# Start of the kernel: activation loads moved to the sync queue, first-norm reciprocal pulled forward, and one weight residual moved from the vector engine to gpsimd

A Trainium2 kernel in raw Bass, reviewed for correctness before it was run.

## The reference

~~~python
import math
import jax, jax.numpy as jnp
from jax import lax
import numpy as np
D_MODEL = 1024
BATCH = 1
SEQ = 256
DEPTH = 1
DEC_BATCH = 8
DEC_SEQ = 4
PAST_LEN = 2048
PAGE_SIZE = 128
HG_HEADS = 4
HG_DK = 128
HG_DV = 128
HG_WIDTH_K = HG_HEADS * HG_DK
HG_WIDTH_V = HG_HEADS * HG_DV
HG_CHUNK = 64
AT_HEADS = 8
AT_DH = 64
AT_WIDTH = AT_HEADS * AT_DH
MOBA_BLOCK = 256
MOBA_TOPK = 3
Q_BLOCK = 128
ROPE_THETA = 10000.0
D_FF = -(-8 * D_MODEL // (3 * 256)) * 256
EPS = 1e-6
IN_SIZES = (HG_WIDTH_K, HG_WIDTH_K, HG_WIDTH_V, HG_WIDTH_V, AT_WIDTH, AT_WIDTH, AT_WIDTH, D_MODEL, D_MODEL)
IN_COLS = sum(IN_SIZES)
kernel_name = "hybrid_hgrn2_moba_decoder_step"
def rmsnorm(x, w):
    xf = x.astype(jnp.float32)
    y = xf * lax.rsqrt(jnp.mean(xf * xf, axis=-1, keepdims=True) + EPS)
    return (y * w.astype(jnp.float32)).astype(x.dtype)
def rope(x, pos):
    half = x.shape[-1] // 2
    inv = ROPE_THETA ** (-jnp.arange(half, dtype=jnp.float32) / half)
    ang = pos.astype(jnp.float32)[:, None] * inv[None, :]
    cos = jnp.cos(ang)[None, :, None, :]
    sin = jnp.sin(ang)[None, :, None, :]
    xf = x.astype(jnp.float32)
    x1, x2 = xf[..., :half], xf[..., half:]
    return jnp.concatenate([x1 * cos - x2 * sin, x2 * cos + x1 * sin], axis=-1).astype(x.dtype)
def hgrn2_recurrence(q, k, v, logf, s0, chunk):
    B, T, H, _ = q.shape
    n = T // chunk
    def to_chunks(a):
        return a.astype(jnp.float32).reshape(B, n, chunk, H, a.shape[-1]).transpose(1, 0, 3, 2, 4)
    qc, kc, vc, gc = to_chunks(q), to_chunks(k), to_chunks(v), to_chunks(logf)
    causal = jnp.tril(jnp.ones((chunk, chunk), dtype=bool))[None, None, :, :, None]
    def step(S, inp):
        qi, ki, vi, gi = inp
        b = jnp.cumsum(gi, axis=2)
        o_inter = jnp.einsum('bhtd,bhde->bhte', qi * jnp.exp(b), S)
        diff = b[:, :, :, None, :] - b[:, :, None, :, :]
        decay = jnp.exp(jnp.where(causal, diff, -jnp.inf))
        a = jnp.einsum('bhtd,bhsd,bhtsd->bhts', qi, ki, decay)
        o = o_inter + jnp.einsum('bhts,bhse->bhte', a, vi)
        b_last = b[:, :, -1, :]
        S_new = jnp.exp(b_last)[..., None] * S + jnp.einsum('bhsd,bhse->bhde', ki * jnp.exp(b_last[:, :, None, :] - b), vi)
        return S_new, o
    S, o = lax.scan(step, s0.astype(jnp.float32), (qc, kc, vc, gc))
    o = o.transpose(1, 0, 3, 2, 4).reshape(B, T, H, v.shape[-1])
    return o, S
def moba_attend(q, k, v, q_pos):
    B, L, H, dh = k.shape
    nb = -(-L // MOBA_BLOCK)
    pad = nb * MOBA_BLOCK - L
    def blocks(a):
        if pad:
            a = jnp.pad(a, ((0, 0), (0, pad), (0, 0), (0, 0)))
        return a.reshape(B, nb, MOBA_BLOCK, H, dh)
    kb, vb = blocks(k), blocks(v)
    kmean = jnp.mean(kb.astype(jnp.float32), axis=2)
    ksel = max(1, min(MOBA_TOPK, nb - 1))
    scale = dh ** -0.5
    gather_sel = jax.vmap(jax.vmap(lambda a_bh, s_bh: a_bh[s_bh], in_axes=(2, 0)), in_axes=(0, 0))
    def chunk_fn(args):
        qc, pc = args
        Qc = qc.shape[1]
        qh = qc.astype(jnp.float32).transpose(0, 2, 1, 3) * scale
        own = pc // MOBA_BLOCK
        gate = jnp.einsum('bhqd,bnhd->bhqn', qh, kmean)
        past_ok = jnp.arange(nb)[None, :] < own[:, None]
        gate = jnp.where(past_ok[None, None], gate, -jnp.inf)
        _, sel = lax.top_k(gate, ksel)
        sel_ok = sel < own[None, None, :, None]
        k_sel = gather_sel(kb, sel).astype(jnp.float32)
        v_sel = gather_sel(vb, sel).astype(jnp.float32)
        k_own = kb[:, own].astype(jnp.float32)
        v_own = vb[:, own].astype(jnp.float32)
        s_sel = jnp.einsum('bhqd,bhqkld->bhqkl', qh, k_sel)
        s_sel = jnp.where(sel_ok[..., None], s_sel, -jnp.inf).reshape(B, H, Qc, ksel * MOBA_BLOCK)
        kpos_own = own[:, None] * MOBA_BLOCK + jnp.arange(MOBA_BLOCK)[None, :]
        s_own = jnp.einsum('bhqd,bqlhd->bhql', qh, k_own)
        s_own = jnp.where((kpos_own <= pc[:, None])[None, None], s_own, -jnp.inf)
        p = jax.nn.softmax(jnp.concatenate([s_sel, s_own], axis=-1), axis=-1)
        p_sel = p[..., :ksel * MOBA_BLOCK].reshape(B, H, Qc, ksel, MOBA_BLOCK)
        p_own = p[..., ksel * MOBA_BLOCK:]
        o = jnp.einsum('bhqkl,bhqkld->bhqd', p_sel, v_sel) + jnp.einsum('bhql,bqlhd->bhqd', p_own, v_own)
        return o.transpose(0, 2, 1, 3).astype(qc.dtype)
    Tq = q.shape[1]
    if Tq > Q_BLOCK and Tq % Q_BLOCK == 0:
        nq = Tq // Q_BLOCK
        qs = q.reshape(B, nq, Q_BLOCK, H, dh).transpose(1, 0, 2, 3, 4)
        ps = q_pos.reshape(nq, Q_BLOCK)
        o = lax.map(chunk_fn, (qs, ps))
        return o.transpose(1, 0, 2, 3, 4).reshape(B, Tq, H, dh)
    return chunk_fn((q, q_pos))
def hybrid_layer(x, c, pos0, s0, k_past, v_past, lb, w_ada, b_ada, g_pre1, g_post1, w_in, g_onorm,
                 w_proj_a, w_proj_b, w_out, g_pre2, g_post2, w_gu, w_down):
    B, T, _ = x.shape
    mod = jnp.dot(jax.nn.silu(c), w_ada) + b_ada
    sh1, sc1, gt1, sh2, sc2, gt2 = [m[:, None, :] for m in jnp.split(mod, 6, axis=-1)]
    h = rmsnorm(x, g_pre1) * (1.0 + sc1) + sh1
    proj = jnp.dot(h, w_in)
    splits = np.cumsum(IN_SIZES)[:-1].tolist()
    hq, hf, hi, hg, aq, ak, av, ua, ub = jnp.split(proj, splits, axis=-1)
    f = lb + (1.0 - lb) * jax.nn.sigmoid(hf.astype(jnp.float32))
    logf = jnp.log(f)
    kin = 1.0 - f
    chunk = HG_CHUNK if T % HG_CHUNK == 0 else T
    o_a, s_new = hgrn2_recurrence(hq.reshape(B, T, HG_HEADS, HG_DK), kin.reshape(B, T, HG_HEADS, HG_DK),
                                  hi.reshape(B, T, HG_HEADS, HG_DV), logf.reshape(B, T, HG_HEADS, HG_DK), s0, chunk)
    o_a = rmsnorm(o_a, g_onorm) * jax.nn.silu(hg.reshape(B, T, HG_HEADS, HG_DV).astype(jnp.float32))
    o_a = o_a.reshape(B, T, HG_WIDTH_V).astype(x.dtype)
    pos = pos0 + jnp.arange(T, dtype=jnp.int32)
    q = rope(aq.reshape(B, T, AT_HEADS, AT_DH), pos)
    k = rope(ak.reshape(B, T, AT_HEADS, AT_DH), pos)
    v = av.reshape(B, T, AT_HEADS, AT_DH)
    k_all = jnp.concatenate([k_past.astype(k.dtype), k], axis=1)
    v_all = jnp.concatenate([v_past.astype(v.dtype), v], axis=1)
    o_b = moba_attend(q, k_all, v_all, pos).reshape(B, T, AT_WIDTH)
    merged = jax.nn.sigmoid(ua) * jnp.dot(o_a, w_proj_a) + jax.nn.sigmoid(ub) * jnp.dot(o_b, w_proj_b)
    x = x + gt1 * rmsnorm(jnp.dot(merged, w_out), g_post1)
    h = rmsnorm(x, g_pre2) * (1.0 + sc2) + sh2
    g_, u_ = jnp.split(jnp.dot(h, w_gu), 2, axis=-1)
    x = x + gt2 * rmsnorm(jnp.dot(jax.nn.silu(g_) * u_, w_down), g_post2)
    return x, s_new, k, v
def setup_inputs(seed: int = 0) -> dict:
    key = jax.random.key(seed)
    ks = jax.random.split(key, 24)
    f32 = jnp.float32
    n_pages = PAST_LEN // PAGE_SIZE
    n_pool = (5 * DEC_BATCH * n_pages + 3) // 4
    def nrm(k, shape, scale):
        return jax.random.normal(k, shape, f32) * scale
    def gain(k, shape):
        return 1.0 + 0.02 * jax.random.normal(k, shape, f32)
    page_table = jax.random.permutation(ks[7], n_pool)[:DEC_BATCH * n_pages].reshape(DEC_BATCH, n_pages).astype(jnp.int32)
    return {
        "x_prompt": nrm(ks[0], (BATCH, SEQ, D_MODEL), 1.0),
        "x_sample": nrm(ks[1], (DEC_BATCH, DEC_SEQ, D_MODEL), 1.0),
        "c_prompt": nrm(ks[2], (BATCH, D_MODEL), 1.0),
        "c_sample": nrm(ks[3], (DEC_BATCH, D_MODEL), 1.0),
        "state_hgrn": nrm(ks[4], (DEPTH, DEC_BATCH, HG_HEADS, HG_DK, HG_DV), 0.5),
        "cache_k": nrm(ks[5], (DEPTH, n_pool, PAGE_SIZE, AT_HEADS, AT_DH), 1.0),
        "cache_v": nrm(ks[6], (DEPTH, n_pool, PAGE_SIZE, AT_HEADS, AT_DH), 1.0),
        "page_table": page_table,
        "hg_lb": nrm(ks[8], (DEPTH + 1, HG_WIDTH_K), 1.0),
        "w_ada": nrm(ks[9], (DEPTH, D_MODEL, 6 * D_MODEL), 0.5 * D_MODEL ** -0.5),
        "b_ada": nrm(ks[10], (DEPTH, 6 * D_MODEL), 0.01),
        "g_pre1": gain(ks[11], (DEPTH, D_MODEL)),
        "g_post1": gain(ks[12], (DEPTH, D_MODEL)),
        "w_in": nrm(ks[13], (DEPTH, D_MODEL, IN_COLS), D_MODEL ** -0.5),
        "g_onorm": gain(ks[14], (DEPTH, HG_DV)),
        "w_proj_a": nrm(ks[15], (DEPTH, HG_WIDTH_V, D_MODEL), HG_WIDTH_V ** -0.5),
        "w_proj_b": nrm(ks[16], (DEPTH, AT_WIDTH, D_MODEL), AT_WIDTH ** -0.5),
        "w_out": nrm(ks[17], (DEPTH, D_MODEL, D_MODEL), D_MODEL ** -0.5),
        "g_pre2": gain(ks[18], (DEPTH, D_MODEL)),
        "g_post2": gain(ks[19], (DEPTH, D_MODEL)),
        "w_gu": nrm(ks[20], (DEPTH, D_MODEL, 2 * D_FF), D_MODEL ** -0.5),
        "w_down": nrm(ks[21], (DEPTH, D_FF, D_MODEL), D_FF ** -0.5),
    }
def reference(x_prompt, x_sample, c_prompt, c_sample, state_hgrn, cache_k, cache_v, page_table, hg_lb,
              w_ada, b_ada, g_pre1, g_post1, w_in, g_onorm, w_proj_a, w_proj_b, w_out, g_pre2, g_post2,
              w_gu, w_down):
    bp = x_prompt.shape[0]
    bs = x_sample.shape[0]
    n_pages = page_table.shape[1]
    lb_all = jnp.cumsum(jax.nn.softmax(hg_lb.astype(jnp.float32), axis=0), axis=0)
    xp, xs = x_prompt, x_sample
    sp_l, ss_l, kp_l, vp_l, ks_l, vs_l = [], [], [], [], [], []
    for l in range(DEPTH):
        w = (w_ada[l], b_ada[l], g_pre1[l], g_post1[l], w_in[l], g_onorm[l], w_proj_a[l], w_proj_b[l],
             w_out[l], g_pre2[l], g_post2[l], w_gu[l], w_down[l])
        s0 = jnp.zeros((bp, HG_HEADS, HG_DK, HG_DV), jnp.float32)
        empty = jnp.zeros((bp, 0, AT_HEADS, AT_DH), xp.dtype)
        xp, sp, kp, vp = hybrid_layer(xp, c_prompt, 0, s0, empty, empty, lb_all[l], *w)
        k_past = cache_k[l][page_table].reshape(bs, n_pages * PAGE_SIZE, AT_HEADS, AT_DH)
        v_past = cache_v[l][page_table].reshape(bs, n_pages * PAGE_SIZE, AT_HEADS, AT_DH)
        xs, ss, ksn, vsn = hybrid_layer(xs, c_sample, PAST_LEN, state_hgrn[l], k_past, v_past, lb_all[l], *w)
        sp_l.append(sp.astype(state_hgrn.dtype))
        ss_l.append(ss.astype(state_hgrn.dtype))
        kp_l.append(kp.astype(cache_k.dtype))
        vp_l.append(vp.astype(cache_v.dtype))
        ks_l.append(ksn.astype(cache_k.dtype))
        vs_l.append(vsn.astype(cache_v.dtype))
    return (xp, xs, jnp.stack(sp_l), jnp.stack(ss_l), jnp.stack(kp_l), jnp.stack(vp_l), jnp.stack(ks_l), jnp.stack(vs_l))
_drawn_inputs = setup_inputs
def setup_inputs(seed=0):
    import zlib
    import numpy as np
    out = dict(_drawn_inputs(seed))
    spreads = {}
    factors = {'g_pre1': 2.971, 'g_post1': 8.0, 'g_onorm': 8.0, 'g_pre2': 22.618, 'g_post2': 31.822}
    for name, (base, spread) in spreads.items():
        noise = np.random.default_rng([zlib.crc32(name.encode()), seed]).standard_normal(out[name].shape)
        drawn = base * np.exp(spread * noise) if base else spread * noise
        out[name] = __import__('jax').numpy.asarray(drawn.astype(out[name].dtype))
    for name, factor in factors.items():
        out[name] = (out[name] * factor).astype(out[name].dtype)
    return out
~~~

## The kernel before

This version passed the check below.

Parts that the change does not touch are left out, as marked.

~~~python
from contextlib import ExitStack
import numpy as np
import concourse.bass as bass
from concourse import mybir
F32 = mybir.dt.float32
F32R = mybir.dt.float32r
I32 = mybir.dt.int32
U8 = mybir.dt.uint8
ALU = mybir.AluOpType
ACT = mybir.ActivationFunctionType
AX = mybir.AxisListType.X
P = 128
D = 1024
DT = D // P
TP = 256
NSEQ, TS = 8, 4
TSA = NSEQ * TS
T = TP + TSA
CC = 1 + NSEQ
HH, DK = 4, 128
AH, DH = 8, 64
PAIRS = AH // 2
PAST, PAGE = 2048, 128
NPG = PAST // PAGE
MB = 256
NB = PAST // MB
TOPK = 3
DFF = 2816
EPS = 1e-6
NEG = -1.0e30
INW = 5632
PT_ = INW // P
HQ, HF, HI, HG, AQ, AK, AV, UA, UB = 0, 4, 8, 12, 16, 20, 24, 28, 36
NSLOT = 4
BK = 4
BC = 512
KEYS = PAST + 32
SW = KEYS // 4 + 24
SW = 17 * 32
WQ = 17 * P
LEVELS = [64, 32, 16, 8, 4, 2, 1]
R_ADA, R_PRE1, R_POST1, R_PRE2, R_POST2, R_LB, R_ON, R_ALL = 0, 48, 56, 64, 72, 80, 88, 89
def constants():
# ... lines 44 to 58 left out
    pos = np.concatenate([np.arange(TP), np.tile(PAST + np.arange(TS), NSEQ)]).astype(np.float32)
# ... lines 60 to 66 left out
    c["carry"] = np.tile(start, (P, 1))
# ... lines 68 to 75 left out
    c["tie"] = np.tile(tie.reshape(1, -1), (P, 1))
    c["ownhead"] = (p[:, None] % 32 // TS == np.arange(AH)[None, :]).astype(float)
    c["sumheads"] = ((p[:, None] // 32 == np.arange(16)[None, :] // TS) & (p[:, None] % TS == np.arange(16)[None, :] % TS)).astype(float)
    c["seq"] = (p[:, None] // TS == np.arange(NSEQ)[None, :]).astype(float)
    at, n = {}, 0
    c["pad"] = np.zeros((P, -sum(v.shape[1] for v in c.values()) % 8))
# ... lines 82 to 85 left out
def level_masks():
    s, t = np.arange(P)[:, None], np.arange(P)[None, :]
    lv = [(s // (2 * m) == t // (2 * m)) & (s % (2 * m) < m) & (t % (2 * m) >= m) for m in LEVELS]
    return np.stack(lv + [s == t], 1).astype(np.int32)
def build(nc, inp, out):
    _, at = constants()
    NCONST = max(e for _, e in at.values())
    FIRST = at["eps"][1]
    base = (nc.sbuf_base + 31) // 32 * 32
    place = {}
    def sb(name, shape, dt=F32, over=None, off=0):
        nonlocal base
        size = int(np.prod(shape[1:])) * (1 if dt == U8 else 4)
        if over is None:
            o = base
            base += (size + 31) // 32 * 32
# ... lines 102 to 112 left out
    modT = sb("modT", [P, 48, CC])
    gain = sb("gain", [P, DT, CC])
    cst = sb("cst", [P, DT, 2 * CC], F32R)
    cs = sb("cs", [P, DT, CC])
    lbt = sb("lbt", [P, 6, HH])
    rs = sb("rs", [P, T])
    xT = sb("xT", [P, DT, T])
    stat = sb("stat", [P, 400])
    nmx = sb("nmx", [P, 2, 2])
# ... lines 122 to 133 left out
    TB = T * 4
    w_hi = sb("w_hi", [P, 2, BK, BC], F32R, "split_area")
    w_lo = sb("w_lo", [P, 2, BK, BC], F32R, "split_area", 2 * BK * BC * 4)
    KT = sb("KT", [P, 2, 4, 512], F32, "split_area")
    proj = sb("proj", [P, PT_, T], F32, "proj_area")
    xtok = sb("xtok", [P, 3, D], F32, "proj_area")
    prow = sb("prow", [P, P], F32, "proj_area", 3 * D * 4)
    crow = sb("crow", [CC, D], F32, "proj_area", 3 * D * 4 + P * 4)
    h_hi = sb("h_hi", [P, DT, T], F32R, "a_area")
    h_lo = sb("h_lo", [P, DT, T], F32R, "a_area", DT * TB)
    h32 = sb("h32", [P, DT, T], F32, "s_area")
    sq = sb("sq", [P, DT, T], F32, "s_area", DT * TB)
    arow = sb("arow", [2 * CC, BC], F32, "w_area")
# ... lines 147 to 152 left out
    S = sb("S", [P, NSEQ, SW], F32, "s_area")
# ... lines 154 to 182 left out
    ps = nc.alloc_psum_tensor("ps", [P, 8, 512], F32)
    made = {}
    def sem(name):
        if name not in made:
            made[name] = nc.alloc_semaphore(name)
# ... lines 188 to 193 left out
    ident, ones, fold = C("ident"), C("ones"), C("fold")
    pools = {k: inp[k] for k in ("cache_k", "cache_v")}
    AQK = PAIRS
    NA = 46
    SAMP = slice(TP, T)
    YB = (0, 2, 5)
    A_ORDER = [("ada", g) for g in range(4)] + [("in", 0)]
    for i in range(7):
        A_ORDER += [("ada", 4 + i), ("in", 1 + i)]
    A_ORDER += [("ada", 11), ("in", 8), ("in", 9), ("in", 10)]
    KV_SLOT = [(NA + j) % NSLOT for j in range(4)]
    B0 = NA + 64
    def w_src(name, row, col, rows=BK * P, width=BC):
        return inp[name][0, bass.ds(row, rows), bass.ds(col, width)].rearrange("(k p) n -> p k n", p=P)
    def slot4(s):
        return ring[:, s, :].rearrange("p (k n) -> p k n", n=BC)
    def load_pages(queue, pool, b, j, which, landed):
        for q in which:
            pg = queue.value_load(pgt[0:1, bass.ds(b * NPG + (4 * j + q), 1)], min_val=0, max_val=pools[pool].shape[1] - 1)
            queue.dma_start(ring[:, KV_SLOT[j], q * 512:(q + 1) * 512], pools[pool][0, bass.ds(pg, 1), :, :].rearrange("o p n -> p (o n)"))\
                .then_inc(sem(f"{landed}{j}"), 16)
    block = nc.Block()
    with block:
        @block.sync
        def _(sp):
            sp.dma_start(crow[0:1, :], inp["c_prompt"]).then_inc(sem("c_landed"), 16)
            sp.dma_start(crow[1:CC, :], inp["c_sample"]).then_inc(sem("c_landed"), 16)
            n = 0
            for kind, g in A_ORDER[:5]:
                for k in range(2):
                    if n >= NSLOT:
                        sp.wait_ge(sem("lo_split"), 2 * (n - NSLOT + 1))
                    sp.dma_start(slot4(n % NSLOT), w_src("w_" + kind, k * BK * P, g * BC)).then_inc(sem(f"w_landed{n % NSLOT}"), 16)
                    n += 1
            with sp.Fori(0, 7) as i:
                for j, (kind, g0, k) in enumerate([("ada", 4, 0), ("ada", 4, 1), ("in", 1, 0), ("in", 1, 1)]):
                    s = (n + j) % NSLOT
                    sp.wait_ge(sem("lo_split"), i * 8 + 2 * (n + j - NSLOT + 1))
                    sp.dma_start(slot4(s), w_src("w_" + kind, k * BK * P, (i + g0) * BC)).then_inc(sem(f"w_landed{s}"), 16)
            n += 28
            for kind, g in A_ORDER[19:]:
                for k in range(2):
                    sp.wait_ge(sem("lo_split"), 2 * (n - NSLOT + 1))
                    sp.dma_start(slot4(n % NSLOT), w_src("w_" + kind, k * BK * P, g * BC)).then_inc(sem(f"w_landed{n % NSLOT}"), 16)
                    n += 1
            assert n == NA
            sp.wait_ge(sem("table_landed"), 16)
            for j in range(4):
                sp.wait_ge(sem("lo_split"), 2 * (NA - NSLOT + j + 1))
                load_pages(sp, "cache_k", 0, j, range(3), "k_landed")
            with sp.Fori(1, NSEQ) as b:
                for j in range(4):
# ... lines 246 to 251 left out
            for g in range(4):
                sp.dma_start(S0[:, 2 * g:2 * g + 2], inp["state_hgrn"][0, 2 * g:2 * g + 2].rearrange("b h d e -> d b h e")).then_inc(sem("s0_landed"), 16)
            with sp.Fori(1, NSEQ) as b:
                for j in range(4):
# ... lines 256 to 258 left out
            for cg in range(2):
                for name in ("w_proj_a", "w_proj_b"):
                    sp.wait_ge(sem("value_slots"), n - NSLOT - (NA + 32) + 1)
                    sp.dma_start(slot4(n % NSLOT), w_src(name, 0, cg * BC)).then_inc(sem(f"w_landed{n % NSLOT}"), 16)
                    n += 1
            for cg in range(2):
                for k in range(2):
                    sp.wait_ge(sem("lo_split"), 2 * (n - NSLOT - 64 + 1))
                    sp.dma_start(slot4(n % NSLOT), w_src("w_out", k * BK * P, cg * BC)).then_inc(sem(f"w_landed{n % NSLOT}"), 16)
                    n += 1
            def load_gu(n_of, s, g, k):
                sp.wait_ge(sem("lo_split"), n_of * 2)
                for half in range(2):
                    sp.dma_start(slot4(s)[:, :, half * 256:(half + 1) * 256], w_src("w_gu", k * BK * P, half * DFF + g * 256, width=256))\
                        .then_inc(sem(f"gu_landed{s}"), 16)
            for k in range(2):
# ... lines 275 to 280 left out
            for cg in range(2):
                for c in range(6):
                    rows = min(BK, DFF // P - BK * c)
                    sp.wait_ge(sem("lo_split"), 2 * (n - NSLOT - 64 + 1))
                    sp.dma_start(slot4(n % NSLOT)[:, 0:rows, :], w_src("w_down", c * BK * P, cg * BC, rows=rows * P))\
                        .then_inc(sem(f"w_landed{n % NSLOT}"), 16)
                    n += 1
            for half in range(2):
                c = slice(half * 512, half * 512 + 512)
                for tt in (0, 2, 1):
                    sp.wait_ge(sem("y_tok1" if tt == 1 else "y_tok02"), half + 1 if tt == 1 else 2 * half + 1 + tt // 2)
                    if tt < 2:
                        sp.dma_start(out["y_prompt"][0, tt * P:(tt + 1) * P, c], ytok[:, tt, c]).then_inc(sem("y_stored"), 16)
                    else:
                        sp.dma_start(out["y_sample"].rearrange("b t d -> (b t) d")[:, c], ytok[0:TSA, 2, c]).then_inc(sem("y_stored"), 16)
            sp.wait_ge(sem("y_stored"), 96)
        @block.gpsimd
        def _(pool):
            pool.dma_start(prow[R_ADA:R_ADA + 48, :], inp["b_ada"].rearrange("o (r n) -> (o r) n", n=P)).then_inc(sem("par_landed"), 16)
            for r, name in ((R_PRE1, "g_pre1"), (R_POST1, "g_post1"), (R_PRE2, "g_pre2"), (R_POST2, "g_post2")):
                pool.dma_start(prow[r:r + 8, :], inp[name].rearrange("o (r n) -> (o r) n", n=P)).then_inc(sem("par_landed"), 16)
            pool.dma_start(prow[R_LB:R_LB + 8, :], inp["hg_lb"].rearrange("o (r n) -> (o r) n", n=P)).then_inc(sem("par_landed"), 16)
            pool.dma_start(prow[R_ON:R_ON + 1, :], inp["g_onorm"]).then_inc(sem("par_landed"), 16)
            pool.dma_start(pgt[:, :], inp["page_table"].rearrange("(o a) b -> o (a b)", o=1)).then_inc(sem("table_landed"), 16)
            pool.dma_start(const[:, FIRST:], inp["const"][:, FIRST:]).then_inc(sem("const1_landed"), 16)
            pool.dma_start(lvl_i[:, :, :], inp["lvl"]).then_inc(sem("lvl_landed"), 16)
            def h_lower(time):
                for k in range(DT):
                    pool.wait_ge(sem("h_hi"), time * DT + k + 1)
                    pool.tensor_tensor(h_lo[:, k, :], h32[:, k, :], h_hi[:, k, :].bitcast(F32), ALU.subtract).then_inc(sem("h_lo"), 1)
            pool.wait_ge(sem("x_sq"), 1)
            for i, n in enumerate((4, 2, 1)):
                if i:
                    pool.wait_ge(sem("x_folded"), i)
                pool.tensor_tensor(sq[:, 0:n, :], sq[:, 0:n, :], sq[:, n:2 * n, :], ALU.add).then_inc(sem("x_folded"), 1)
            h_lower(0)
            pool.wait_ge(sem("lvl_landed"), 16)
            pool.tensor_copy(lvl[:, :, :], lvl_i[:, :, :]).then_inc(sem("lvl_ready"), 1)
            pool.wait_ge(sem("lvl_ready"), 1)
            pool.wait_ge(sem("mod_rows_turned"), 12)
            pool.memset(Wq[:, :, :], 0.0).then_inc(sem("wq_zero"), 1)
            pool.wait_ge(sem("wq_zero"), 1)
            pool.wait_ge(sem("v_tok"), 1)
            pool.dma_start(out["v_prompt"][0, 0].rearrange("(t p) h d -> p t (h d)", p=P), vtok[:, 0:2, :]).then_inc(sem("v_stored"), 16)
            pool.dma_start(out["v_sample"][0].rearrange("b t h d -> (b t) (h d)"), vtok[0:TSA, 2, :]).then_inc(sem("v_stored"), 16)
            def queries(b, levels=0):
                if b >= 2:
                    pool.wait_ge(sem("kt_used"), 4 * (b - 1))
                for a in range(4):
                    rows = slice(32 * a, 32 * a + 32)
                    step = 2 * P + TS
                    dst = Wq[rows, b % 2, a * 32:a * 32 + AH * step].rearrange("p (h x) -> p h x", x=step)[:, :, 0:2 * P]
                    if a == 0 and b >= 2:
                        pool.wait_ge(sem("lv_diff"), min(levels + 2, 7))
                        if levels:
                            pool.wait_ge(sem("lv_ready"), levels)
                    ins = pool.tensor_copy(dst.rearrange("p h (c y) -> p h c y", y=P)[:, :, :, 0:TS],
# ... lines 338 to 340 left out
            def diff(li):
# ... lines 342 to 346 left out
                if li >= 2:
                    pool.wait_ge(sem("gram_done"), li)
                pool.tensor_tensor(xv[:, :, :, m:2 * m], bv[:, :, :, m:2 * m], mid, ALU.subtract)
                pool.tensor_tensor(xv[:, :, :, 0:m], mid, bv[:, :, :, 0:m], ALU.subtract).then_inc(sem("lv_diff"), 1)
            def scale_level(li):
                m, x = LEVELS[li], hx[li % 2]
                r = TP if m > 2 else T
                pool.wait_ge(sem("lv_exp"), li + 1)
                for half, src in ((1, proj[:, HQ:HQ + 4, :]), (0, proj[:, HF:HF + 4, :])):
                    sv = src[:, :, 0:r].rearrange("p h (n k) -> p h n k", k=2 * m)[:, :, :, half * m:half * m + m]
                    xv = x[:, :, 0:r].rearrange("p h (n k) -> p h n k", k=2 * m)[:, :, :, half * m:half * m + m]
                    ins = pool.tensor_tensor(xv, xv, sv, ALU.mult)
                ins.then_inc(sem("lv_ready"), 1)
# ... lines 360 to 371 left out
                if li % 2 == 0:
                    queries(3 + li // 2, li + 1)
            queries(7, 7)
            for j in range(4):
                pool.wait_ge(sem("key_slots"), 4 * NSEQ - 3 + j)
                load_pages(pool, "cache_v", 0, j, [3], "v3_landed")
            with pool.Fori(1, NSEQ) as b:
                for j in range(4):
                    pool.wait_ge(sem("value_slots"), b * 4 + (j - 3))
                    load_pages(pool, "cache_v", b, j, [3], "v3_landed")
            pool.wait_ge(sem("v_stored"), 32)
            pool.wait_ge(sem("k_stored"), 32)
            h_lower(1)
        @block.scalar
        def _(act):
            step = [0]
            def link(ins):
                step[0] += 1
                ins.then_inc(sem("act_step"), 1)
                act.wait_ge(sem("act_step"), step[0])
            act.dma_start(const[:, 0:FIRST], inp["const"][:, 0:FIRST]).then_inc(sem("const0_landed"), 16)
            act.dma_start(xtok[:, 0:2, :], inp["x_prompt"][0].rearrange("(t p) d -> p t d", p=P)).then_inc(sem("x_landed"), 16)
            act.dma_start(xtok[0:TSA, 2, :], inp["x_sample"].rearrange("b t d -> (b t) d")).then_inc(sem("x_landed"), 16)
            act.wait_ge(sem("rows_turned"), 1)
            link(act.activation(cs[:, :, :], ps[:, 7, 0:DT * CC].rearrange("p (k c) -> p k c", c=CC), ACT.Silu))
            act.activation(cst[:, :, 0:CC], cs[:, :, :], ACT.Copy).then_inc(sem("c_hi"), 1)
            def hi(w, landed, s, count, par, rows=BK):
                act.wait_ge(sem(f"{landed}{s}"), count)
                for half in range(2):
                    if not isinstance(w, int) or w >= 2:
                        act.wait_ge(sem("w_used"), w * 2 + (half - 3))
                    k = slice(half * rows // 2, (half + 1) * rows // 2)
                    act.activation(w_hi[:, par, k, :], slot4(s)[:, k, :], ACT.Copy).then_inc(sem("hi_split"), 1)
            def hi_a(n):
                hi(n, "w_landed", n % NSLOT, 16 * (n // NSLOT + 1), n % 2)
            def evac_ada(g, w):
                act.wait_ge(sem("w_used"), w * 2 + 2)
                if not isinstance(g, int) or g >= 1:
                    act.wait_ge(sem("mod_rows_turned"), g)
                act.activation(arow[:, :], ps[0:2 * CC, 4, :], ACT.Copy).then_inc(sem("ada_rows"), 1)
            def evac_in(g, w):
                for j in range(4):
                    if j < 3:
                        act.wait_ge(sem("tile_done"), g * 3 + (j + 1))
                    else:
                        act.wait_ge(sem("w_used"), w * 2 + 2)
                    act.activation(proj[:, bass.ds(g * 4 + j, 1), :], ps[:, j:j + 1, 0:T], ACT.Copy).then_inc(sem("tile_out"), 1)
            def h_upper(time):
                for k in range(DT):
                    act.wait_ge(sem("h_ready"), time * DT + k + 1)
                    act.activation(h_hi[:, k, :], h32[:, k, :], ACT.Copy).then_inc(sem("h_hi"), 1)
            hi_a(0)
            hi_a(1)
            for k in range(0, DT, 2):
                act.wait_ge(sem("x_turned"), k + 2)
                act.activation(xT[:, k:k + 2, :], ps[:, k % 4:k % 4 + 2, 0:T], ACT.Copy).then_inc(sem("x_ready"), 1)
            act.wait_ge(sem("rows_turned"), 2)
            act.activation(cols[:, :], ps[:, 6, 0:R_ALL], ACT.Copy).then_inc(sem("cols_ready"), 1)
            for g in range(1, 4):
                hi_a(2 * g)
                evac_ada(g - 1, 2 * g - 1)
                hi_a(2 * g + 1)
            act.wait_ge(sem("x_sum"), 1)
            act.wait_ge(sem("const0_landed"), 16)
            act.activation(rs[:, :], ps[:, 7, 0:T], ACT.Sqrt, scale=1.0 / D, bias=C("eps")).then_inc(sem("root"), 1)
            evac_ada(3, 7)
            hi_a(8)
            h_upper(0)
            hi_a(9)
            with act.Fori(0, 7) as i:
                hi(i * 4 + 10, "w_landed", 2, i * 16 + 48, 0)
                evac_in(i, i * 4 + 9)
                hi(i * 4 + 11, "w_landed", 3, i * 16 + 48, 1)
                hi(i * 4 + 12, "w_landed", 0, i * 16 + 64, 0)
                evac_ada(i + 4, i * 4 + 11)
                hi(i * 4 + 13, "w_landed", 1, i * 16 + 64, 1)
            act.wait_ge(sem("lb_arg"), 1)
            act.activation(lbt[:, 1:3, :], lbt[:, 1:3, :], ACT.Exp).then_inc(sem("lb_exp"), 1)
            hi_a(38)
            evac_in(7, 37)
            hi_a(39)
            hi_a(40)
            evac_ada(11, 39)
            hi_a(41)
            hi_a(42)
            evac_in(8, 41)
            hi_a(43)
            def keys(b, *blocks):
                for j in blocks:
                    if b == 0:
                        act.wait_ge(sem("lo_split"), 2 * (NA - NSLOT + j + 1))
                    else:
                        act.wait_ge(sem("key_slots"), 4 * b + j - 3)
                    load_pages(act, "cache_k", b, j, [3], "k_landed")
            hi_a(44)
            act.wait_ge(sem("table_landed"), 16)
            keys(0, 0)
            evac_in(9, 43)
            hi_a(45)
            act.wait_ge(sem("v_turned"), 1)
            act.activation(vtok[:, 0:2, :], ps[:, 4:6, :], ACT.Copy)
# ... lines 473 to 538 left out
            for b in range(NSEQ):
                act.wait_ge(sem("s_chosen"), b + 1)
                act.activation(S[:, b, :], S[:, b, :], ACT.Exp, bias=stat[:, 304 + b:305 + b], accum_out=stat[:, 320 + b:321 + b]).then_inc(sem("s_exp"), 1)
            value_pages(1, 0, 1, 2, 3)
            value_pages(2, 0, 1, 2)
# ... lines 544 to 551 left out
            for t in range(2):
                act.activation(hx[1][:, :, t * P:(t + 1) * P], ps[:, 4 + t, :].rearrange("p (h d) -> p h d", h=HH), ACT.Sqrt, scale=1.0 / DK, bias=C("eps"))
            act.activation(hx[1][:, :, SAMP], ps[:, 6, 0:HH * TSA].rearrange("p (h d) -> p h d", h=HH), ACT.Sqrt, scale=1.0 / DK, bias=C("eps")).then_inc(sem("o_root"), 1)
            value_pages(3, 1, 2)
            act.wait_ge(sem("state_p"), 1)
# ... lines 557 to 560 left out
            for h in range(AH + 1):
# ... lines 562 to 568 left out
                if h < AH:
                    act.wait_ge(sem("pa_masked"), h + 1)
                    for t in range(2):
                        a, e = (0, P) if t == 0 else (P, 3 * P)
                        ins = act.activation(pa[:, h % 2, a:e], pa[:, h % 2, a:e], ACT.Exp, bias=nmx[:, h % 2, t:t + 1], accum_out=den[:, h % 2, t:t + 1])
                    ins.then_inc(sem("pa_exp"), 1)
                if h >= 1:
# ... lines 576 to 619 left out
            act.wait_ge(sem("y1_sum"), 1)
            act.activation(rs[:, :], ps[:, 4, 0:T], ACT.Sqrt, scale=1.0 / D, bias=C("eps")).then_inc(sem("root"), 1)
            for k in range(DT):
                act.wait_ge(sem("x1_ready"), k + 1)
                act.activation(sq[:, k, :], xT[:, k, :], ACT.Square).then_inc(sem("x1_sq"), 1)
            act.wait_ge(sem("x1_sum"), 1)
            act.activation(rs[:, :], ps[:, 5, 0:T], ACT.Sqrt, scale=1.0 / D, bias=C("eps")).then_inc(sem("root"), 1)
            h_upper(1)
            def gates(g, base):
# ... lines 629 to 663 left out
            act.wait_ge(sem("y2_sum"), 1)
            act.activation(rs[:, :], ps[:, 4, 0:T], ACT.Sqrt, scale=1.0 / D, bias=C("eps")).then_inc(sem("root"), 1)
            for half in range(2):
                act.wait_ge(sem("y_turned"), half + 1)
                act.activation(ytok[:, 0, half * 512:(half + 1) * 512], ps[:, YB[0] + half, :], ACT.Copy).then_inc(sem("y_tok02"), 1)
                act.activation(ytok[0:TSA, 2, half * 512:(half + 1) * 512], ps[0:TSA, YB[2] + half, :], ACT.Copy).then_inc(sem("y_tok02"), 1)
        @block.vector
        def _(dve):
# ... lines 672 to 675 left out
                dve.wait_ge(sem("dve_step"), step[0])
            def lo(w, s, par, rows=BK):
                for half in range(2):
                    dve.wait_ge(sem("hi_split"), w * 2 + (half + 1))
                    k = slice(half * rows // 2, (half + 1) * rows // 2)
                    dve.tensor_tensor(w_lo[:, par, k, :], slot4(s)[:, k, :], w_hi[:, par, k, :].bitcast(F32), ALU.subtract).then_inc(sem("lo_split"), 1)
            def lo_a(n):
                lo(n, n % NSLOT, n % 2)
            def mod_add(g):
                dve.wait_ge(sem("mod_rows_turned"), g + 1)
                dve.tensor_tensor(modT[:, bass.ds(g * 4, 4), :], ps[:, 5, 0:4 * CC].rearrange("p (k c) -> p k c", c=CC),
                                  over(cols[:, bass.ds(g * 4 + R_ADA, 4)], 2, CC), ALU.add).then_inc(sem("mod_ready"), 1)
            def mark(ins):
                step[0] += 1
                ins.then_inc(sem("dve_step"), 1)
                return step[0]
            def need(n):
                dve.wait_ge(sem("dve_step"), n)
            def normed(dst, src, tmp, g, s, root, done):
                sv = lambda x: x[:, :, SAMP].rearrange("p k (b t) -> p k b t", t=TS)
                link(dve.tensor_tensor(sv(tmp), sv(src), over(g[:, :, 1:CC], 3, TS), ALU.mult))
                dve.wait_ge(sem("root"), root)
                link(dve.reciprocal(rs[:, :], rs[:, :]))
                link(dve.tensor_tensor(tmp[:, :, SAMP], tmp[:, :, SAMP], over(rs[:, SAMP], 1, DT), ALU.mult))
                at = mark(dve.tensor_tensor(sv(dst), sv(tmp), sv(dst) if s is None else over(s[:, :, 1:CC], 3, TS), ALU.add))
                t = [mark(dve.tensor_tensor(tmp[:, 0, 0:TP], src[:, 0, 0:TP], rs[:, 0:TP], ALU.mult))]
                for k in range(DT):
                    if k + 1 < DT:
                        t.append(mark(dve.tensor_tensor(tmp[:, k + 1, 0:TP], src[:, k + 1, 0:TP], rs[:, 0:TP], ALU.mult)))
                    need(t[k])
                    if s is None:
                        ins = dve.scalar_tensor_tensor(dst[:, k, 0:TP], tmp[:, k, 0:TP], g[:, k, 0:1], dst[:, k, 0:TP], ALU.mult, ALU.add)
                    else:
                        ins = dve.tensor_scalar(dst[:, k, 0:TP], tmp[:, k, 0:TP], g[:, k, 0:1], s[:, k, 0:1], ALU.mult, ALU.add)
                    ins.then_inc(sem(done), 1)
            def part(k):
                return modT[:, 8 * k:8 * k + 8, :]
            dve.wait_ge(sem("c_hi"), 1)
            dve.tensor_tensor(cst[:, :, CC:2 * CC], cs[:, :, :], cst[:, :, 0:CC].bitcast(F32), ALU.subtract).then_inc(sem("c_lo"), 1)
            lo_a(0)
            lo_a(1)
            dve.wait_ge(sem("x_ready"), DT // 2)
            dve.tensor_tensor(sq[:, :, :], xT[:, :, :], xT[:, :, :], ALU.mult).then_inc(sem("x_sq"), 1)
            for g in range(1, 4):
                lo_a(2 * g)
                lo_a(2 * g + 1)
                mod_add(g - 1)
            mod_add(3)
            dve.wait_ge(sem("mod_ready"), 4)
            link(dve.scalar_tensor_tensor(gain[:, :, :], part(1), 1.0, over(cols[:, R_PRE1:R_PRE1 + DT], 2, CC), ALU.add, ALU.mult))
            normed(h32, xT, h32, gain, part(0), 1, "h_ready")
            lo_a(8)
            lo_a(9)
            with dve.Fori(0, 7) as i:
                lo(i * 4 + 10, 2, 0)
                lo(i * 4 + 11, 3, 1)
                lo(i * 4 + 12, 0, 0)
                lo(i * 4 + 13, 1, 1)
                mod_add(i + 4)
            lb0, lb1 = cols[:, R_LB:R_LB + 4], cols[:, R_LB + 4:R_LB + 8]
            link(dve.tensor_tensor(lbt[:, 0, :], lb0, lb1, ALU.max))
            dve.tensor_tensor(lbt[:, 1, :], lb0, lbt[:, 0, :], ALU.subtract)
            dve.tensor_tensor(lbt[:, 2, :], lb1, lbt[:, 0, :], ALU.subtract).then_inc(sem("lb_arg"), 1)
            for n in range(38, 42):
                lo_a(n)
            mod_add(11)
            lo_a(42)
            cosb, sinb = over(C("cos"), 1, 4), over(C("sin"), 1, 4)
            dve.wait_ge(sem("const1_landed"), 16)
            for j, (t0, scale) in enumerate(((AQ, DH ** -0.5), (AK, 1.0))):
                dve.wait_ge(sem("swapped"), j + 1)
                x = proj[:, t0:t0 + 4, :]
                link(dve.scalar_tensor_tensor(sq[:, 4 * j:4 * j + 4, :], ps[:, 4:8, 0:T], scale, sinb, ALU.mult, ALU.mult))
                dve.nop().then_inc(sem("swap_used"), 1)
                link(dve.scalar_tensor_tensor(x, x, scale, cosb, ALU.mult, ALU.mult))
                dve.tensor_tensor(x, x, sq[:, 4 * j:4 * j + 4, :], ALU.add).then_inc(sem("roped"), 1)
                lo_a(43 + j)
            link(dve.memset(Qbd[:, :, :, :], 0.0))
            dve.wait_ge(sem("roped"), 2)
            for pair in range(PAIRS):
                for hl in range(2):
                    rows = slice(64 * hl, 64 * hl + 64)
                    c = (2 * pair + hl) * TS
                    ins = dve.tensor_copy(Qbd[rows, pair, :, c:c + TS], proj[rows, AQ + pair, SAMP].rearrange("p (b t) -> p b t", t=TS))
            ins.then_inc(sem("q_blocks"), 1)
            lo_a(45)
            dve.wait_ge(sem("lb_exp"), 1)
            link(dve.tensor_tensor(lbt[:, 3, :], lbt[:, 1, :], lbt[:, 2, :], ALU.add))
            link(dve.reciprocal(lbt[:, 3, :], lbt[:, 3, :]))
            link(dve.tensor_tensor(lbt[:, 4, :], lbt[:, 1, :], lbt[:, 3, :], ALU.mult))
            link(dve.tensor_scalar(lbt[:, 5, :], lbt[:, 4, :], -1.0, 1.0, ALU.mult, ALU.add))
# ... lines 767 to 821 left out
            kp, ks = hkt[:, :, 0:TP].rearrange("p h (n k) -> p h n k", k=P), hkt[:, :, SAMP].rearrange("p h (n k) -> p h n k", k=TS)
            dve.tensor_tensor(kp, bp[:, :, :, P - 1:P].broadcast_to([P, HH, 2, P]), bp, ALU.subtract)
            dve.tensor_tensor(ks, bs[:, :, :, TS - 1:TS].broadcast_to([P, HH, NSEQ, TS]), bs, ALU.subtract).then_inc(sem("kd_ready"), 1)
            turn_keys(4)
            dve.memset(hA[:, :, :, :], 0.0)
# ... lines 827 to 871 left out
            dve.wait_ge(sem("max_spread"), 1)
            dve.tensor_scalar(shift, ps[:, 1, 64:72], -1.0, None, ALU.mult).then_inc(sem("shift_ready"), 1)
            dve.wait_ge(sem("d_done"), 1)
            for b in range(NSEQ):
# ... lines 876 to 929 left out
            def pa_norm(h):
                dve.wait_ge(sem("pa_exp"), h + 1)
                link(dve.reciprocal(den[:, h % 2, :], den[:, h % 2, :]))
                dve.tensor_scalar(pa[:, h % 2, 0:P], pa[:, h % 2, 0:P], den[:, h % 2, 0:1], None, ALU.mult)
                dve.tensor_scalar(pa[:, h % 2, P:3 * P], pa[:, h % 2, P:3 * P], den[:, h % 2, 1:2], None, ALU.mult).then_inc(sem("pa_ready"), 1)
            for h in range(AH):
                if h in (1, 3):
# ... lines 937 to 941 left out
                if h == 5:
                    dve.wait_ge(sem("oab_hi"), 1)
                    dve.tensor_tensor(oa_lo[:, :, :], proj[:, HQ:HQ + 4, :], oa_hi[:, :, :].bitcast(F32), ALU.subtract).then_inc(sem("oab_lo"), 1)
            sample_out(0)
            def lo_b(w, rows=BK):
# ... lines 947 to 955 left out
            def m_lower(cg):
                dve.wait_ge(sem("m_hi"), cg + 1)
                dve.tensor_tensor(m_lo[:, 4 * cg:4 * cg + 4, :], proj[:, UA + 4 * cg:UA + 4 * cg + 4, :],
                                  m_hi[:, 4 * cg:4 * cg + 4, :].bitcast(F32), ALU.subtract).then_inc(sem("m_lo"), 1)
            def y1_squares(cg):
                for a, e in ((0, 4),) if cg == 0 else ((4, 5), (5, 6), (6, 7), (7, 8)):
# ... lines 962 to 965 left out
            dve.wait_ge(sem("oab_hi"), 2)
            dve.tensor_tensor(ob_lo[:, :, :], proj[:, AQ:AQ + 4, :], ob_hi[:, :, :].bitcast(F32), ALU.subtract).then_inc(sem("oab_lo"), 1)
            lo_b(47)
            dve.wait_ge(sem("sig_u"), 1)
# ... lines 970 to 997 left out
            def f_lower(g):
                dve.wait_ge(sem("f_hi"), g + 1)
                dve.tensor_tensor(f_lo[:, bass.ds(g * 2, 2), :], fu[:, :, :], f_hi[:, bass.ds(g * 2, 2), :].bitcast(F32), ALU.subtract).then_inc(sem("f_lo"), 1)
            dve.nop().then_inc(sem("fu_ready"), 1)
            dve.nop().then_inc(sem("f_lo"), 1)
# ... lines 1003 to 1030 left out
            for half in range(2):
                dve.wait_ge(sem("y_turned"), half + 1)
                dve.tensor_copy(ytok[:, 1, half * 512:(half + 1) * 512], ps[:, YB[1] + half, :]).then_inc(sem("y_tok1"), 1)
        @block.tensor
        def _(pe):
            def three(dst, lhs, x_hi, x_lo, first, last):
# ... lines 1037 to 1039 left out
                return pe.matmul(dst, l, x_hi, start=False, stop=last)
            def ada(w, par, k, g=None):
                if k == 0 and g is not None:
                    pe.wait_ge(sem("ada_rows"), g)
                for kt in range(BK):
                    if kt % 2 == 0:
                        pe.wait_ge(sem("lo_split"), w * 2 + (kt // 2 + 1))
                    c = k * BK + kt
                    pe.matmul(ps[0:2 * CC, 4, :], cst[:, c, :], w_hi[:, par, kt, :], start=c == 0, stop=False)
# ... lines 1049 to 1051 left out
            def turn_ada(g):
# ... lines 1053 to 1057 left out
                ins.then_inc(sem("mod_rows_turned"), 1)
            def dense(w, par, x_hi, x_lo, kts, first, last, done, bank0=0, free=None, rows=BK):
                for half in range(2):
                    pe.wait_ge(sem("lo_split"), w * 2 + (half + 1))
                    for j in range(4):
                        if free is not None and half == 0:
# ... lines 1064 to 1069 left out
                        elif last and done and half == 1:
                            ins.then_inc(sem(done), 1)
            pe.wait_ge(sem("const0_landed"), 16)
            pe.wait_ge(sem("c_landed"), 32)
            for k in range(DT):
# ... lines 1075 to 1078 left out
            ada(1, 1, 1)
            pe.wait_ge(sem("x_landed"), 32)
            for k in range(DT):
                if k >= 4 and k % 2 == 0:
# ... lines 1083 to 1089 left out
            for g in range(1, 4):
# ... lines 1091 to 1093 left out
                if g == 1:
                    pe.wait_ge(sem("x_folded"), 3)
                    pe.matmul(ps[:, 7, 0:T], ones, sq[:, 0, :], start=True, stop=True).then_inc(sem("x_sum"), 1)
            turn_ada(3)
            pe.wait_ge(sem("h_lo"), 4)
# ... lines 1099 to 1321 left out
            pe.wait_ge(sem("m_lo"), 1)
            def sum_squares(src, which, first, last, bank, done, each=None):
                for i, k in enumerate(which):
                    if each:
# ... lines 1326 to 1343 left out
            dense(55, 1, h_hi, h_lo, 4, False, True, "gu_done")
            pe.wait_ge(sem("root"), 3)
            with pe.Fori(0, 5) as i:
                pe.wait_ge(sem("fu_ready"), i * 2 + 1)
# ... lines 1348 to 1374 left out
INPUTS = ["x_prompt", "x_sample", "c_prompt", "c_sample", "state_hgrn", "cache_k", "cache_v", "page_table", "hg_lb",
          "w_ada", "b_ada", "g_pre1", "g_post1", "w_in", "g_onorm", "w_proj_a", "w_proj_b", "w_out", "g_pre2", "g_post2",
          "w_gu", "w_down"]
OUTPUTS = {
# ... lines 1379 to 1383 left out
def kernel(**inputs):
# ... lines 1385 to 1392 left out
    inp = {k: nc.dram_tensor(k, a.shape, mybir.dt.from_np(a.dtype), kind="ExternalInput").ap() for k, a in arrays.items()}
    out = {k: nc.dram_tensor("out_" + k, s, F32, kind="ExternalOutput").ap() for k, s in OUTPUTS.items()}
# ... lines 1395 to 1398 left out
~~~

## The change

The change shortens the path from the modulation projections to the first input projection. The activations are queued on the sync engine behind the first two weight pieces. The root and reciprocal of the first norm run inside the third modulation group instead of after the last one. The low half of weight piece 8 is computed on gpsimd while the vector engine normalises, and the scalar engine splits that piece before it evacuates the fourth modulation group.

~~~diff
--- before.py
+++ after.py
@@ -220,8 +220,11 @@
             sp.dma_start(crow[1:CC, :], inp["c_sample"]).then_inc(sem("c_landed"), 16)
             n = 0
             for kind, g in A_ORDER[:5]:
                 for k in range(2):
+                    if n == 2:
+                        sp.dma_start(xtok[:, 0:2, :], inp["x_prompt"][0].rearrange("(t p) d -> p t d", p=P)).then_inc(sem("x_landed"), 16)
+                        sp.dma_start(xtok[0:TSA, 2, :], inp["x_sample"].rearrange("b t d -> (b t) d")).then_inc(sem("x_landed"), 16)
                     if n >= NSLOT:
                         sp.wait_ge(sem("lo_split"), 2 * (n - NSLOT + 1))
                     sp.dma_start(slot4(n % NSLOT), w_src("w_" + kind, k * BK * P, g * BC)).then_inc(sem(f"w_landed{n % NSLOT}"), 16)
                     n += 1
@@ -312,8 +315,12 @@
             for i, n in enumerate((4, 2, 1)):
                 if i:
                     pool.wait_ge(sem("x_folded"), i)
                 pool.tensor_tensor(sq[:, 0:n, :], sq[:, 0:n, :], sq[:, n:2 * n, :], ALU.add).then_inc(sem("x_folded"), 1)
+            for half in range(2):
+                pool.wait_ge(sem("hi_split"), 16 + half + 1)
+                k = slice(half * 2, half * 2 + 2)
+                pool.tensor_tensor(w_lo[:, 0, k, :], slot4(0)[:, k, :], w_hi[:, 0, k, :].bitcast(F32), ALU.subtract).then_inc(sem("lo_split"), 1)
             h_lower(0)
             pool.wait_ge(sem("lvl_landed"), 16)
             pool.tensor_copy(lvl[:, :, :], lvl_i[:, :, :]).then_inc(sem("lvl_ready"), 1)
             pool.wait_ge(sem("lvl_ready"), 1)
@@ -389,10 +396,8 @@
                 step[0] += 1
                 ins.then_inc(sem("act_step"), 1)
                 act.wait_ge(sem("act_step"), step[0])
             act.dma_start(const[:, 0:FIRST], inp["const"][:, 0:FIRST]).then_inc(sem("const0_landed"), 16)
-            act.dma_start(xtok[:, 0:2, :], inp["x_prompt"][0].rearrange("(t p) d -> p t d", p=P)).then_inc(sem("x_landed"), 16)
-            act.dma_start(xtok[0:TSA, 2, :], inp["x_sample"].rearrange("b t d -> (b t) d")).then_inc(sem("x_landed"), 16)
             act.wait_ge(sem("rows_turned"), 1)
             link(act.activation(cs[:, :, :], ps[:, 7, 0:DT * CC].rearrange("p (k c) -> p k c", c=CC), ACT.Silu))
             act.activation(cst[:, :, 0:CC], cs[:, :, :], ACT.Copy).then_inc(sem("c_hi"), 1)
             def hi(w, landed, s, count, par, rows=BK):
@@ -430,13 +435,14 @@
             for g in range(1, 4):
                 hi_a(2 * g)
                 evac_ada(g - 1, 2 * g - 1)
                 hi_a(2 * g + 1)
-            act.wait_ge(sem("x_sum"), 1)
-            act.wait_ge(sem("const0_landed"), 16)
-            act.activation(rs[:, :], ps[:, 7, 0:T], ACT.Sqrt, scale=1.0 / D, bias=C("eps")).then_inc(sem("root"), 1)
+                if g == 2:
+                    act.wait_ge(sem("x_sum"), 1)
+                    act.wait_ge(sem("const0_landed"), 16)
+                    act.activation(rs[:, :], ps[:, 7, 0:T], ACT.Sqrt, scale=1.0 / D, bias=C("eps")).then_inc(sem("root"), 1)
+            hi_a(8)
             evac_ada(3, 7)
-            hi_a(8)
             h_upper(0)
             hi_a(9)
             with act.Fori(0, 7) as i:
                 hi(i * 4 + 10, "w_landed", 2, i * 16 + 48, 0)
@@ -693,10 +699,13 @@
                 dve.wait_ge(sem("dve_step"), n)
             def normed(dst, src, tmp, g, s, root, done):
                 sv = lambda x: x[:, :, SAMP].rearrange("p k (b t) -> p k b t", t=TS)
                 link(dve.tensor_tensor(sv(tmp), sv(src), over(g[:, :, 1:CC], 3, TS), ALU.mult))
-                dve.wait_ge(sem("root"), root)
-                link(dve.reciprocal(rs[:, :], rs[:, :]))
+                if root is None:
+                    dve.wait_ge(sem("rs_ready"), 1)
+                else:
+                    dve.wait_ge(sem("root"), root)
+                    link(dve.reciprocal(rs[:, :], rs[:, :]))
                 link(dve.tensor_tensor(tmp[:, :, SAMP], tmp[:, :, SAMP], over(rs[:, SAMP], 1, DT), ALU.mult))
                 at = mark(dve.tensor_tensor(sv(dst), sv(tmp), sv(dst) if s is None else over(s[:, :, 1:CC], 3, TS), ALU.add))
                 t = [mark(dve.tensor_tensor(tmp[:, 0, 0:TP], src[:, 0, 0:TP], rs[:, 0:TP], ALU.mult))]
                 for k in range(DT):
@@ -719,13 +728,16 @@
             for g in range(1, 4):
                 lo_a(2 * g)
                 lo_a(2 * g + 1)
                 mod_add(g - 1)
+                if g == 2:
+                    dve.wait_ge(sem("root"), 1)
+                    dve.reciprocal(rs[:, :], rs[:, :]).then_inc(sem("rs_ready"), 1)
             mod_add(3)
             dve.wait_ge(sem("mod_ready"), 4)
             link(dve.scalar_tensor_tensor(gain[:, :, :], part(1), 1.0, over(cols[:, R_PRE1:R_PRE1 + DT], 2, CC), ALU.add, ALU.mult))
-            normed(h32, xT, h32, gain, part(0), 1, "h_ready")
-            lo_a(8)
+            normed(h32, xT, h32, gain, part(0), None, "h_ready")
+            dve.wait_ge(sem("lo_split"), 18)
             lo_a(9)
             with dve.Fori(0, 7) as i:
                 lo(i * 4 + 10, 2, 0)
                 lo(i * 4 + 11, 3, 1)
~~~

## The check

The check is the build for the chip, then a run in the instruction-level simulator with its race detector on. The run must end, and the outputs must be finite and agree with the reference within bounds. The ways it can end:

A. it passes
B. a data race: two accesses to the same memory (SBUF, PSUM or DRAM) that nothing orders, a PSUM bank conflict among them
C. a semaphore race: a wait that different increments can meet, or an increment or clear that is not ordered with a wait and can change what the wait sees
D. deadlock or hang: instructions wait on each other for ever, whether the build finds the cycle, the simulator stops, or the run times out
E. NaN or inf turns up in an output or on the way
F. wrong values: finite, but they differ from the reference by more than the check allows
G. a read of memory that was never written or still holds another tile's data, or an access out of bounds
H. the build refuses the kernel: no space, an operand or instruction that the hardware rules do not allow, or a check of the builder such as low-precision accumulation
I. the chip stops the program with an error

## The review, before the run

**`lo_split`, now incremented by two engines (highest risk).** Before the change only the vector engine incremented it, so value 2w+half+1 named exactly one half of piece w. Now DVE adds 1..16 for pieces 0..7. Gpsimd then adds two for piece 8, and DVE resumes with piece 9. The waiters compare only the total, so gpsimd's increments must come after DVE's sixteenth.

Gpsimd is gated by `pool.wait_ge(sem("hi_split"), 16 + half + 1)`, that is 17 and 18, which the scalar engine reaches in `hi_a(8)`. That call waits for:
- `w_landed0` at 48. Sync issues that load after `lo_split` reaches 2*(8-4+1) = 10.
- `w_used` at 8*2-3 = 13 and then 14, which is piece 6 consumed.

Neither wait involves piece 7. Formerly `evac_ada(3, 7)` stood in front of `hi_a(8)`. Its `w_used >= 16` proved that the tensor engine had consumed piece 7, and therefore that DVE's sixteenth increment had happened. The change puts `hi_a(8)` first and removes that order.

Worked through: `w_used` = 13 proves only 13 DVE increments. The first gpsimd increment can therefore be number 14, 15, 16 or 17.
- PE in `ada` for piece 7 waits `lo_split >= 15`. Fourteen from DVE and one from gpsimd satisfy it, and PE could read `w_lo[:, 1]` before DVE has written piece 7.
- Piece 6's second half waits for 14, which thirteen plus one can meet.
- Sync's piece 10 load into slot 2 also waits for 14 (i = 0, j = 0). It could overwrite the slot while DVE still reads the second half of piece 6.

Timing probably favours the intended order. Gpsimd must wait for one more scalar copy, and by the Trainium skill's page "GPSIMD Engine Reference" a two-input op there takes about twice the vector engine's time. No semaphore guarantees the order, though.

**The added `dve.wait_ge(sem("lo_split"), 18)`.** It makes all 18 increments precede piece 9, so the count is unambiguous from there on. It does nothing for values 14 to 17.

**Piece 8 buffers.** Gpsimd overwrites piece 6 in `w_lo[:, 0]` half by half. `hi_split` 17 and 18 carry `w_used` 13 and 14, so the old readers are finished. Slot 0 is reloaded with piece 12 at `lo_split >= 18`, which needs both gpsimd halves. Safe.

**`rs`.** The scalar engine writes it and signals `root`. DVE waits for `root` 1, inverts it in place and signals `rs_ready`; `normed` waits for that. The later calls keep roots 2, 3 and 4. Safe.

**PSUM bank 7.** `x_sum` comes from PE in its group 1, and the scalar engine reads the bank after `hi_a(5)`. The bank is read earlier than before, so no later writer gets closer. Safe.

**Deadlock.** PE emits `x_sum` after `x_folded` reaches 3, which needs the activation load and, of the split pieces, only the early ones. DVE's wait on `root` follows `mod_add(1)`, and the scalar engine needs nothing later from DVE to reach the root. Gpsimd's piece 8 work does not wait for `h_hi`. No cycle found.

**Activation load.** Two transfers give `x_landed` 32 and PE waits for 32. They are queued before sync's first `lo_split` wait (n = 4). `xtok` shares `proj_area`, but `proj` is written only later. Safe.

**Types and numerics.** Gpsimd already writes an F32R residual in `h_lower`. The operands are in SBUF and the arithmetic is the same subtraction. Safe.

Least trust: the gpsimd increments of `lo_split` together with `hi_a(8)` placed before `evac_ada(3, 7)`. A race detector that checks whether a wait can be met by different increments should object here.

A 0.12, B 0.09, C 0.73, D 0.02, E 0.005, F 0.02, G 0.005, H 0.005, I 0.005.

Forecast: C.

## The result

The version failed with a semaphore race.

~~~text
SemaphoreRace: Pool (I-1090) increments semaphore 106:lo_split from 16 to 17 and is not ordered after SP (I-7444)'s wait for it >= 14, which can be met by DVE (I-3149) (incremented it to 14) and also by this update: on hardware the wait may pass after either.
~~~

## The repair

A later version passed the same check. Against the failing version:

~~~diff
--- before.py
+++ after.py
@@ -310,18 +310,19 @@
             def h_lower(time):
                 for k in range(DT):
                     pool.wait_ge(sem("h_hi"), time * DT + k + 1)
                     pool.tensor_tensor(h_lo[:, k, :], h32[:, k, :], h_hi[:, k, :].bitcast(F32), ALU.subtract).then_inc(sem("h_lo"), 1)
             pool.wait_ge(sem("x_sq"), 1)
             for i, n in enumerate((4, 2, 1)):
                 if i:
                     pool.wait_ge(sem("x_folded"), i)
                 pool.tensor_tensor(sq[:, 0:n, :], sq[:, 0:n, :], sq[:, n:2 * n, :], ALU.add).then_inc(sem("x_folded"), 1)
+            pool.wait_ge(sem("lo_split"), 16)
             for half in range(2):
                 pool.wait_ge(sem("hi_split"), 16 + half + 1)
                 k = slice(half * 2, half * 2 + 2)
                 pool.tensor_tensor(w_lo[:, 0, k, :], slot4(0)[:, k, :], w_hi[:, 0, k, :].bitcast(F32), ALU.subtract).then_inc(sem("lo_split"), 1)
             h_lower(0)
             pool.wait_ge(sem("lvl_landed"), 16)
             pool.tensor_copy(lvl[:, :, :], lvl_i[:, :, :]).then_inc(sem("lvl_ready"), 1)
             pool.wait_ge(sem("lvl_ready"), 1)
             pool.wait_ge(sem("mod_rows_turned"), 12)
~~~

## Why

**What the count meant before.** Only the vector engine raised `lo_split`: once per half of each piece, two per piece. A value of 2w + half + 1 therefore named one half of one piece. The change gives piece 8 to gpsimd, which adds to the same semaphore. The scheme then holds only if gpsimd's two increments come after the vector engine's sixteenth, the one that ends piece 7.

**What gpsimd waits for.** The new loop waits only with `pool.wait_ge(sem("hi_split"), 16 + half + 1)`. The scalar engine reaches 17 in the first half of `hi_a(8)`. That call needs two things:
- `w_landed0` at 48. Sync issues the load of piece 8 at `lo_split` 2*(8-4+1) = 10.
- `w_used` at 8*2+0-3 = 13, the first half of piece 6 consumed, taking two `w_used` steps per piece (the increment is in lines left out). The tensor engine takes that half after `lo_split` 13.

Nothing stronger stands earlier in the scalar engine's code, where `evac_ada(2, 5)` asks for `w_used` 12. So thirteen vector increments are proven, not sixteen.

**How the order was lost.** In the old code `evac_ada(3, 7)` stood before `hi_a(8)`. Its `w_used` 7*2+2 = 16 proves piece 7 consumed, and so sixteen vector increments. The change put `hi_a(8)` first, and gpsimd relied on a `hi_split` value that no longer carried that proof.

**The message.** Sync's wait for 14 comes from its first `Fori`, where n = 10: with i = 0 and j = 0 the target is 0*8 + 2*(10+0-4+1) = 14. At i = 1 and j = 0 it is 22, and the waits before the loop stop at 12. It guards the load of piece 10 into slot 2, which holds piece 6. The fourteenth vector increment, the end of the read of piece 6, should meet it. Thirteen vector increments and one from gpsimd would also meet it.

In the simulated run the vector engine was ahead: it brought the count to 14, and gpsimd's update went from 16 to 17. The detector objected to the missing order, not to a wrong value it had seen.

**The repair.** The one added line is `pool.wait_ge(sem("lo_split"), 16)` before the gpsimd loop. Until gpsimd adds, only the vector engine can raise the count, and it stops at 16 because `dve.wait_ge(sem("lo_split"), 18)` precedes `lo_a(9)`. So 16 has one meaning, and gpsimd's increments can only be the seventeenth and eighteenth.

Every wait for 16 or less is then met by the vector engine alone, even where sync has not yet reached its wait. This is a cure: the new order is the one the count assumes. The line is the whole repair, and that version passed. The existing wait for 18 still does its part, keeping values above 18 unambiguous.

Putting `evac_ada(3, 7)` back before `hi_a(8)` should supply the same order through `w_used` 16 (not run).

**Not settled.** The tool printed one pair. By the code, the waits for 14, 15 and 16 on the tensor engine and for 16 on sync had the same weakness. No message shown confirms them.

## On a chip

It could do harm, depending on timing: if gpsimd's increment came before the vector engine's fourteenth, sync could overwrite slot 2 while the vector engine still reads piece 6, and if it came before the fifteenth or sixteenth, the tensor engine could read stale `w_lo[:, 1]`, giving wrong values with no error. The simulated run had the intended order, and no chip run is shown. This rests on the code and on the tool's words "on hardware the wait may pass after either".

## The review in hindsight

The forecast was right, down to the reported wait. The deciding step was asking what `hi_split` 17 proves. The review compared `w_used` 13 in `hi_a(8)` with the `w_used >= 16` that `evac_ada(3, 7)` used to put in front of it, and so counted thirteen proven increments against the sixteen needed. It then found sync's wait for 14 at i = 0 and j = 0, and it did not let favourable timing close the question.

One paragraph is too generous. It says "`hi_split` 17 and 18 carry `w_used` 13 and 14, so the old readers are finished", and it ends with "Safe." For 18 that leans on the tensor engine's wait for `lo_split` 14, which the review had just shown thirteen plus one can meet. In that case `w_used` 14 does not prove that the vector engine has finished the second half of piece 6. Gpsimd's write to `w_lo[:, 0, 2:4]` and the scalar engine's write to the same half of `w_hi` then lose their order too. The list of exposed waits also leaves out the tensor engine's wait for 16 and sync's wait for 16 at i = 0 and j = 1.

## What to carry to other kernels

When work moves to another engine, both engines raise one counting semaphore and its waits take each value to name one particular increment, list every wait on that count and show that the new increments come after the old engine's last one before them and before its next one. A wait on some other semaphore helps only if its chain proves that count, so follow it with numbers, and do it again when the code around it is reordered. A wait by the second engine for the first engine's last count before the handover, placed before the second engine's first increment, gave the missing order here, where the first engine was itself held until the second's increments were in. A run in which the count rises in the intended order is not proof of that order.
